# A change to a kernel

A Trainium2 kernel in Tile. Each change is traced through the code before it is run; then its result is given, and at the end why.

## The inputs

From the reference program:

~~~python
D_MODEL = 1024
BATCH = 1
SEQ = 128
DEPTH = 2
DEC_BATCH = 1
DEC_SEQ = 512
PAST_LEN = 256
GRID_W = 64
HEAD_DIM = 64
ROPE_BASE = 10000.0
Q_BLOCK = 128
NEG_INF = -1e30
MOD_CHUNKS = 6
GQA_HEADS = 4
GQA_KV_HEADS = 2
GQA_GROUP = GQA_HEADS // GQA_KV_HEADS
NA_HEADS = 4
NA_KH = 8
NA_KW = 16
DN_HEADS = 4
DN_DK = 64
DN_DV = 64
DN_CONV = 4
DN_CHUNK = 64
DN_QKV = DN_HEADS * (2 * DN_DK + DN_DV)
MLA_HEADS = 4
MLA_Q_LORA = 256
MLA_KV_LORA = 128
MLA_NOPE = 64
MLA_ROPE = 32
MLA_V = 64
MLA_SCALE = (MLA_NOPE + MLA_ROPE) ** -0.5
MIX_W = GQA_HEADS * HEAD_DIM + NA_HEADS * HEAD_DIM + DN_HEADS * DN_DV + MLA_HEADS * MLA_V
D_FF = -(-8 * D_MODEL // (3 * 256)) * 256
IN_SIZES = (GQA_HEADS * HEAD_DIM, GQA_KV_HEADS * HEAD_DIM, GQA_KV_HEADS * HEAD_DIM,
            NA_HEADS * HEAD_DIM, NA_HEADS * HEAD_DIM, NA_HEADS * HEAD_DIM,
            DN_QKV, DN_HEADS * DN_DV, 2 * DN_HEADS, 2 * DN_HEADS,
            MLA_Q_LORA, MLA_KV_LORA, MLA_ROPE)
~~~

The reference program's inputs, by name, type and shape:

~~~text
x_prompt: float32 [1, 128, 1024]
x_sample: float32 [1, 512, 1024]
cache_gqa_k: float32 [1, 2, 256, 2, 64]
cache_gqa_v: float32 [1, 2, 256, 2, 64]
cache_na_k: float32 [1, 2, 256, 4, 64]
cache_na_v: float32 [1, 2, 256, 4, 64]
state_dn: float32 [1, 2, 2, 4, 64, 64]
cache_mla_ckv: float32 [1, 2, 256, 128]
cache_mla_krope: float32 [1, 2, 256, 32]
c: float32 [1, 1024]
c_ctx: float32 [1024]
norm1_g: float32 [2, 1024]
norm2_g: float32 [2, 1024]
w_mod: float32 [2, 1024, 6144]
b_mod: float32 [2, 6144]
w_in: float32 [2, 1024, 2736]
w_out: float32 [2, 1024, 1024]
gqa_qn_g: float32 [2, 64]
gqa_kn_g: float32 [2, 64]
na_bias: float32 [2, 4, 15, 31]
dn_conv_w: float32 [2, 4, 768]
dn_a_log: float32 [2, 2, 4]
dn_dt_bias: float32 [2, 2, 4]
dn_out_g: float32 [2, 64]
mla_qn_g: float32 [2, 256]
mla_wq_up: float32 [2, 256, 384]
mla_kvn_g: float32 [2, 128]
mla_wkv_up: float32 [2, 128, 512]
ffn_w_gate: float32 [2, 1024, 2816]
ffn_w_up: float32 [2, 1024, 2816]
ffn_w_down: float32 [2, 2816, 1024]
final_g: float32 [1024]
~~~

## The kernel

This version passes the check below. Parts that the changes do not touch are left out, as marked.

~~~python
import heapq
import math
from collections import defaultdict
from contextlib import ExitStack
import numpy as np
import concourse.bass as bass
import concourse.tile as tile
from concourse import mybir
F32 = mybir.dt.float32
F32R = mybir.dt.float32r
I32 = mybir.dt.int32
AF = mybir.ActivationFunctionType
# ... lines 13 to 17 left out
KD = 8
NS = 512
NP = 128
T = NS + NP
HB = 256
SPLIT = (slice(0, HB), slice(HB, T))
L = 2
PAST = 256
# ... lines 26 to 32 left out
def _rope_tables(dim, pos_row, pos_col):
    half = dim // 4
    inv = (np.float32(10000.0) ** (-np.arange(half, dtype=np.float32) / np.float32(half))).astype(np.float32)
# ... lines 36 to 48 left out
    same = (p[:, None] // 64) == (p[None, :] // 64)
# ... lines 50 to 82 left out
def _layout(inp):
# ... lines 84 to 90 left out
    def kp(w):
# ... lines 92 to 107 left out
    wo = fm(f["w_out"])
# ... lines 109 to 154 left out
class _Event:
    def __init__(self):
        self.at = None
class _Order:
    def __init__(self, **bufs):
        self.now, self.busy, self.bufs = 0.0, defaultdict(list), dict(bufs)
        self.back, self.tasks, self.count = [], [], 0
        self.heat, self.beat = 3500.0, 0.0
    def spawn(self, gen, rank, dense=False):
        self.count += 1
        done = _Event()
        self.tasks.append([rank, self.count, gen, 0.0, done, dense])
        return done
# ... lines 168 to 171 left out
    def via(self, *ops, at=None):
        t = self.now + 0.6 if at is None else at
        for eng, us in ops:
            busy = self.busy[eng] = [b for b in self.busy[eng] if b[1] > self.now]
            for a, b in busy:
                if t + us <= a:
                    break
                t = max(t, b)
            busy.append((t, t + us))
            busy.sort()
            t += us + 0.15
        return t
    def give(self, name, n=1, at=None):
        heapq.heappush(self.back, (self.now if at is None else at, name, n))
# ... lines 186 to 191 left out
    def run(self):
        while self.tasks:
            while self.back and self.back[0][0] <= self.now:
                _, name, n = heapq.heappop(self.back)
# ... lines 196 to 228 left out
class _Banks:
    def __init__(self, **pools):
        self.pools, self.turn = pools, defaultdict(int)
    def tile(self, shape, dt, tag, name):
        self.turn[tag] += 1
        pool, real = self.pools[tag][self.turn[tag] % len(self.pools[tag])]
        return pool.tile(shape, dt, tag=real, name=name)
class _Build:
    def __init__(self, ctx, tc, A):
        self.ctx, self.tc, self.nc, self.A = ctx, tc, tc.nc, A
    def pool(self, name, bufs=1, space=None, side=None):
        st = ExitStack()
        kw = {}
        if space is not None:
            kw["space"] = space
        if side is not None:
            kw["side"] = side
        p = st.enter_context(self.tc.tile_pool(name=name, bufs=bufs, **kw))
        return p, st
    def in_turn(self, ins):
        return self.tc.keep_in_program_order(ins)
    def split(self, hi, lo, src):
        self.nc.scalar.copy(hi, src)
        self.nc.vector.tensor_tensor(out=lo, in0=src, in1=hi.bitcast(F32), op=ALU.subtract)
    def weights(self, src, shape, pool=None, bufs=2, parts=None):
        nc = self.nc
        st = self.wp.tile(shape, F32, tag="wst", name="wst", bufs=3)
        nc.sync.dma_start(out=st, in_=src)
        hi, lo = parts or [(pool or self.wp).tile(shape, F32R, tag=t, name=t, bufs=bufs) for t in ("whi", "wlo")]
        self.split(hi, lo, st)
        n = 1
        for d in shape[1:]:
            n *= d
        self.od.via(("ACT", 0.1 + n / 1200), ("DVE", 0.07 + n / 960))
        return hi, lo
# ... lines 264 to 272 left out
            ts = [tile([128, D], *(("wmd", 2) if e == 4 else ("sg", 3))) for _ in range(2)]
# ... lines 274 to 277 left out
    def put(self, oh, k, a, src, view=None):
# ... lines 279 to 285 left out
    def mm(self, out, lhsT, rhs, start=True, stop=True):
# ... lines 287 to 292 left out
        else:
            side = min(lhsT.shape[0], out.shape[0])
# ... lines 295 to 310 left out
        for _ in range(3):
# ... lines 312 to 314 left out
    def setup(self):
        nc, A, ctx = self.nc, self.A, self.ctx
        cp = self.cp = ctx.enter_context(self.tc.tile_pool(name="const", bufs=1))
        self.wp = ctx.enter_context(self.tc.tile_pool(name="wts", bufs=1))
        self.dp = ctx.enter_context(self.tc.tile_pool(name="dram", bufs=1, space=DRAM))
        cT = cp.tile([128, KD, 2], F32, name="cT")
        nc.sync.dma_start(out=cT, in_=A["cT"])
        pc = cp.tile([128, A["pcol"].shape[1]], F32, name="pcol")
# ... lines 323 to 350 left out
        self.sc = cp.tile([128, KD, 32], F32, name="sc")
# ... lines 352 to 355 left out
        self.dscr = {
# ... lines 357 to 362 left out
            "inv": self.dp.tile([L, 2, 4, 2, 2, 20, 256], F32, name="dinv"),
        }
    def modulation(self, l, groups, ps, pool, ahead, tag="w", lag=False):
        nc, od = self.nc, self.od
# ... lines 367 to 371 left out
                st = pool.tile([128, 4, 256], F32, tag="wmd", name="wmd", bufs=ahead)
# ... lines 373 to 383 left out
        for _ in range(ahead):
# ... lines 385 to 421 left out
            st = pool.tile([128, D], F32, tag="wmd", name="wmd", bufs=2)
# ... lines 423 to 436 left out
    def scales(self, l, which, ks=slice(0, KD)):
# ... lines 438 to 443 left out
    def sumsq(self, x, k, hf, pool, i=None, eng=None):
# ... lines 445 to 447 left out
        first, last = i == 0, i == KD - 1
# ... lines 449 to 457 left out
        st = self.V.tile([128, 5], F32, tag="pv", name="nst")
        tiles = [(q, t) for q in ((0, 1) if hf is None else (hf,)) for t in range((2, 3)[q])]
# ... lines 460 to 468 left out
    def bcast(self, hf, r, ps):
        rb = ps.tile([128, 512], F32, tag="rb", name="nb")
# ... lines 471 to 481 left out
        for g, a, b, _ in rb:
            nc.scalar.activation(hi[:, a:b], t[:, a:b], AF.Identity, bias=self.mods[l][:, sh + k, g:g + 1])
        for g, a, b, _ in rb:
# ... lines 485 to 495 left out
        for _, a, b, r in rb:
# ... lines 497 to 519 left out
    def fm_tile(self, src, rhs, ks, acc, w=None):
        return self.plain(self.fm_steps(src, rhs, ks, acc, w))
    def fm_steps(self, src, rhs, ks, acc, w=None, tags=("w", "w")):
        o = yield from self.fm_group([src], rhs, ks, acc, w and [w], tags)
        return o[0]
    def fm_group(self, srcs, rhs, ks, acc, ws=None, tags=("w", "w")):
        od = self.od
# ... lines 527 to 542 left out
        od = self.od
# ... lines 544 to 565 left out
    def half_steps(self, w, rhs, ks, h, acc, tag="fd"):
        od = self.od
        yield tag, 1
        o = self.half_tile(acc, tag, h)
        n = len(ks)
        for i, k in enumerate(ks):
            for c, (wt, part) in enumerate(((w[0], 0), (w[0], 1), (w[1], 0))):
                self.mm(o, wt[:, i, :], rhs(part, k)[:, SPLIT[h]], i == 0 and c == 0, i == n - 1 and c == 2)
            yield od.now
        return o
    def tm_chunk(self, srcs, h, n, pools, sink, room=None):
        od = self.od
# ... lines 578 to 587 left out
        for i, s in enumerate(srcs):
            wh, wl = self.weights(s, [128, per, n])
            for t in range(5):
                for j in range(per):
                    k = i * per + j
                    lh = [h[:, q, k, 128 * t:128 * t + 128] for q in range(2)]
                    last = t == 4 or t % fit == fit - 1
# ... lines 595 to 601 left out
        for i, (_, tag) in enumerate(pools):
            od.give(tag, at=od.via(("ACT", 0.3 * (i + 1))))
    def ta(self, dt, name, cols):
        return dt.tile([128, 1024], F32, tag="ta", name=name, bufs=3)[:, :cols]
    def conv_tile(self, l, ft, o, dt):
        nc = self.nc
        ci = self.cv.tile([128, 648], F32, tag="cv", name="convin", bufs=4)
# ... lines 609 to 614 left out
        cy = self.cv.tile([128, 648], F32, tag="cv", name="convy", bufs=4)[:, :CONV_W]
# ... lines 616 to 621 left out
        nc, od = self.nc, self.od
# ... lines 623 to 640 left out
            sp = pd.tile([128, 5, 2], F32, tag="dn", name="ssp")
# ... lines 642 to 652 left out
                tp = pd.tile([128, 8, 64], F32, tag="dn", name="tokp")
# ... lines 654 to 664 left out
    def delta_chain(self, l, h, S, dn, dt, ps, pd, first):
        nc, A, od = self.nc, self.A, self.od
        hr = lambda q, k: h[:, q, k]
# ... lines 668 to 673 left out
        def features(fts):
            evs = []
            for ft in fts:
                o = yield from self.fm_steps(A["wfm"][l, ft], hr, range(KD), ps)
# ... lines 678 to 683 left out
            st = self.cv.tile([128, 648], F32, tag="cv", name="crow", bufs=4)
# ... lines 685 to 691 left out
        S["input"].at = od.now
# ... lines 693 to 698 left out
        ev_g = od.spawn(self.gates(l, gz, dn, dt, pd), 0)
        def more(fts, when):
            for e in when:
                yield e
            ev = yield from features(fts)
            for e in ev:
                yield e
        for e in ev_k + [ev_g]:
# ... lines 707 to 709 left out
        evs = [od.spawn(self.chunk_matrices(g, qk, ev_k, dt, pd), 0) for g in range(5)]
        ev_q = od.spawn(more((0, 1), evs[:1]), 0.8, True)
        ev_v = od.spawn(more((4, 5), [S["inv"]]), 0.9, True)
        ev_m = od.spawn(self.query_matrices(qk, evs + [ev_q], pd), 0.7)
        for e in evs:
            yield e
        S["inv"].at = od.now
        rt = yield from self.inverse16(l, dt)
        yield od.spawn(self.inverse(rt, dt, pd), 0)
        for e in (ev_v, ev_m):
# ... lines 720 to 725 stand in the diff
        def prompt():
            sf = yield from self.scan(range(8, 10), None, S, dn, pd)
            nc.sync.dma_start(out=A["ost"][l], in_=sf)
            yield S["gates"]
            yield from self.delta_out(l, [(8, 10)], S, dn, pd)
        def middle():
            yield S["gates"]
            yield from self.delta_out(l, [(2, 6)], S, dn, pd)
        yield od.via(("DVE", 1.3))
        e = od.spawn(prompt(), 0.5)
        s6 = yield from self.scan(range(6), s0, S, dn, pd)
        em = od.spawn(middle(), 0.5)
        yield from self.scan(range(6, 8), s6, S, dn, pd, range(8))
        yield S["gates"]
        yield from self.delta_out(l, [(0, 2), (6, 8)], S, dn, pd)
        yield e
        yield em
    def gates(self, l, gz, dn, dt, ps):
        nc, od = self.nc, self.od
# ... lines 745 to 769 left out
        gp = ps.tile([128, 2, 2, 10, 2], F32, tag="dn", name="gp")
# ... lines 771 to 810 left out
        nc, od = self.nc, self.od
# ... lines 812 to 814 left out
        tt = dt.tile([128, 1024], F32, tag="ta", name="decay", bufs=3)
# ... lines 816 to 823 left out
        p = ps.tile([128, 512], F32, tag="dn", name="decp")
# ... lines 825 to 835 left out
        gp = ps.tile([128, 4, 64], F32, tag="dn", name="gram")
# ... lines 837 to 846 left out
        nc, od = self.nc, self.od
# ... lines 848 to 851 left out
            gp = ps.tile([128, 4, 2, 64], F32, tag="dn", name="gramq")
# ... lines 853 to 863 left out
    def inverse16(self, l, dt):
        nc, od = self.nc, self.od
# ... lines 866 to 876 left out
        X, V, W = t("ivx"), t("ivv"), t("ivw")
        S = W
# ... lines 879 to 888 left out
        for j in range(15):
            sh = [104, 2, j + 1, 15 - j]
            qs = (slice(0, 2), slice(2, 4))
# ... lines 892 to 909 left out
    def inverse(self, rt, dt, ps):
        nc, od = self.nc, self.od
# ... lines 912 to 920 left out
            return ps.tile([128, 2, n, 32], F32, tag="dn", name="invp")
# ... lines 922 to 928 left out
        def first(g, r):
# ... lines 930 to 997 left out
    def scan(self, steps, s, S, dn, ps, seen=()):
        nc, od = self.nc, self.od
# ... lines 1000 to 1006 left out
            return ps.tile(sh, F32, tag="dn", name=name)
        def halves(fn):
# ... lines 1009 to 1014 left out
        for n in steps:
# ... lines 1016 to 1020 left out
            s2 = dn.tile(sh, F32, tag="st", name="st", bufs=4)
            if s is not None:
                nc.gpsimd.tensor_tensor(out=s2, in0=s, in1=wide(self.egl, n), op=ALU.mult)
                yield "dn", 1
                ks = bank("ks")
# ... lines 1026 to 1035 left out
                qs = bank("qs")
# ... lines 1037 to 1076 left out
    def delta_out(self, l, runs, S, dn, ps):
        nc, od = self.nc, self.od
# ... lines 1079 to 1081 left out
        parts, c = [], 0
# ... lines 1083 to 1091 left out
        for _, _, O, rb in parts:
# ... lines 1093 to 1097 left out
            tp = ps.tile([128, 512], F32, tag="dn", name="otp")
# ... lines 1099 to 1119 left out
    def unit(self, score, us, n, at, ps, out):
        od = self.od
        yield "p", 1
        yield "sc", 1
        s = ps.tile([128, 1024], F32, tag="sc", name="sc")
# ... lines 1125 to 1130 left out
        pt, t = yield from self.transposed(p, n, at, ps)
        od.give("p")
        out.append((pt, dg, t))
    def transposed(self, p, n, at, ps):
        nc, od = self.nc, self.od
        pt = at.tile([128, n // 128, 128], F32, tag="pt", name="pt", bufs=3)
# ... lines 1137 to 1150 left out
    def attend(self, score, us, n, vs, put, at, ps, rank):
        nc, od = self.nc, self.od
        bank = []
        def pair(t, outs, evs, first):
# ... lines 1155 to 1158 left out
            if u == 0:
                yield "pv", 1
                bank.append(ps.tile([128, 512], F32, tag="pv", name="pvo"))
# ... lines 1162 to 1175 left out
        evs = []
        for t in range(4):
# ... lines 1178 to 1180 left out
            first = evs[-1] if t % 2 else None
# ... lines 1182 to 1188 left out
    def prompt_attention(self, q, k, v, oh, k0, kd, at, ps):
        nc, od = self.nc, self.od
# ... lines 1191 to 1207 left out
        pt, t = yield from self.transposed(p.rearrange("p a b -> p (a b)"), 512, at, ps)
# ... lines 1209 to 1211 left out
        o = ps.tile([128, 512], F32, tag="pv", name="pvo")
# ... lines 1213 to 1222 left out
        nc, A, od = self.nc, self.A, self.od
# ... lines 1224 to 1255 left out
    def gqa_operands(self, l, g, ar, ma, at, ps):
        nc, A, od = self.nc, self.A, self.od
        cs = ma.tile([128, PAST], F32, tag="gck", name="gck", bufs=1)
        for r in range(2):
            nc.sync.dma_start(out=cs[64 * r:64 * r + 64], in_=A["ckT"][l, g])
        kh, kl = [at.tile([128, 768], F32R, tag="k", name="gk", bufs=2) for _ in range(2)]
        self.split(kh[:, 0:PAST], kl[:, 0:PAST], cs)
        yield "w", 1
        tp = ps.tile([128, 512], F32, tag="w", name="gktp")
        for t in range(4):
            self.turn_over(tp[:, 128 * t:128 * t + 128], ar[:, t, 256:384])
        p = slice(64 * g, 64 * g + 64)
        for r in range(2):
            e = slice(64 * r, 64 * r + 64)
            nc.scalar.copy(kh[e, PAST:768], tp[p])
            self.sub(kl[e, PAST:768], tp[p], kh[e, PAST:768])
        od.give("w", at=od.via(("ACT", 0.6), ("DVE", 0.7)))
        qs = [at.tile([128, 512], F32R, tag="q", name="qst", bufs=2) for _ in range(2)]
        yield "w", 1
        tp = ps.tile([128, 512], F32, tag="w", name="gqtp")
        for t in range(4):
            self.turn_over(tp[:, 128 * t:128 * t + 128], ar[:, t, 128 * g:128 * g + 128])
        for j in range(2):
            p = slice(64 * j, 64 * j + 64)
            nc.scalar.copy(qs[j][0:64], tp[p])
            self.sub(qs[j][64:128], tp[p], qs[j][0:64])
# ... lines 1282 to 1299 stand in the diff
                lq = qs[j][:, 128 * t:128 * t + 128]
                for a, b in ((0, 512), (512, 768)):
                    self.mm(s[:, a:b], lq, kh[:, a:b], True, False)
                    self.mm(s[:, a:b], lq, kl[:, a:b], False, True)
            evs = self.attend(score, 0.0, 768, lambda t, v=v: [v, v], lambda t, f, g=g: self.put(oh, g, 128 * t, f),
                              at, ps, rank + g)
# ... lines 1306 to 1311 stand in the diff
            self.turn_over(tp[:, i], ar[:, 4, 128 * i:128 * i + 128])
        for j in range(2):
            p = slice(64 * j, 64 * j + 64)
            nc.scalar.copy(qp[:, j::2, :], tp[p, 0:2])
            nc.scalar.copy(kp[:, j], tp[p, 2])
        t = od.via(("ACT", 0.8))
        od.give("w", at=t)
        yield t
        yield from self.prompt_attention(qp, lambda h: kp[:, h // 2],
                                         lambda h: ar[:, 4, 384 + 64 * (h // 2):448 + 64 * (h // 2)], oh, 0, 64, at, ps)
        for e in done:
            yield e
    def after(self, evs, **bufs):
        for e in evs:
# ... lines 1326 to 1328 left out
    def mla_norm(self, l, dt, ps, S):
        nc, A, od = self.nc, self.A, self.od
        yield S["inv"]
# ... lines 1332 to 1336 left out
            cr = dt.tile([128, 480], F32, tag="mcr", name="mcr", bufs=1)
# ... lines 1338 to 1371 left out
    def mla_operands(self, l, mp, mk, mt, ats, ps, S):
        nc, A, od = self.nc, self.A, self.od
# ... lines 1374 to 1376 left out
        cq = mp.tile([128, 2, 2, T], F32R, name="mcq")
        ckv = mp.tile([128, 2, PAST + T], F32R, name="mckv")
        kr = mt.tile([128, PAST + T], F32, tag="mt", name="mkr", bufs=2)[0:32]
        nc.sync.dma_start(out=kr[:, 0:PAST], in_=A["ckrT"][l])
        nc.sync.dma_start(out=kr[:, PAST:], in_=lat[3, 0:32])
        kp = S["kp"] = mk.tile([96, 4, 128], F32, name="mkp")
        nc.scalar.copy(kp[64:96], kr[:, 768:896].unsqueeze(1).to_broadcast([32, 4, 128]))
        krs = mp.tile([64, 768], F32R, name="mkrs")
        krs = [krs[0:32], krs[32:64]]
        self.split(krs[0], krs[1], kr[:, 0:768])
        for f in range(3):
            cf = mt.tile([128, PAST + T], F32, tag="mt", name="mcf", bufs=2)
            if f < 2:
                nc.sync.dma_start(out=cf[:, 0:T], in_=lat[f])
                self.split(cq[:, 0, f], cq[:, 1, f], cf[:, 0:T])
            else:
                nc.sync.dma_start(out=cf[:, 0:PAST], in_=A["cckvT"][l])
                nc.sync.dma_start(out=cf[:, PAST:], in_=lat[f])
                self.split(ckv[:, 0], ckv[:, 1], cf)
        wq = self.weights(A["wqup"][l], [128, 2, 512])
        wkv = self.weights(A["wkvup"][l].unsqueeze(1), [128, 1, 512])
        yield od.via(("DMA", 3.0), ("ACT", 3.0), ("DVE", 1.0))
        def up_q(c):
            w = [x[:, :, 128 * c:128 * c + 128] for x in wq]
            return self.fm_steps(None, lambda q, k: cq[:, q, k], range(2), ps, w, ("fd", "w"))
        def give(t):
            od.give("fd", at=t)
            od.give("w", at=t)
        qr, qw = [mt.tile([128, PAST + T], F32, tag="mt", name="mqr", bufs=2)[:, 0:n] for n in (T, NS)]
        o = yield from up_q(2)
        nc.vector.tensor_tensor(out=qr[:, 0:HB], in0=o[0], in1=cos[:, 0, 0:HB], op=ALU.mult)
        nc.vector.tensor_tensor(out=qr[:, HB:NS], in0=o[1][:, 0:NS - HB], in1=cos[:, 0, HB:NS], op=ALU.mult)
        nc.scalar.copy(qr[:, NS:T], o[1][:, NS - HB:])
        give(od.via(("DVE", 0.8)))
        o = yield from up_q(3)
        nc.vector.tensor_tensor(out=qw[:, 0:HB], in0=o[0], in1=cos[:, 1, 0:HB], op=ALU.mult)
        nc.vector.tensor_tensor(out=qw[:, HB:NS], in0=o[1][:, 0:NS - HB], in1=cos[:, 1, HB:NS], op=ALU.mult)
        give(od.via(("DVE", 0.8)))
        nc.vector.tensor_tensor(out=qr[:, 0:NS], in0=qr[:, 0:NS], in1=qw, op=ALU.add)
        qrs = [mp.tile([128, NS], F32R, name=f"mqr{i}") for i in range(2)]
        self.split(qrs[0], qrs[1], qr[:, 0:NS])
        mv = S["mv"] = mk.tile([128, 7, 256], F32, name="mv")
        for t in range(0, 7, 2):
            n = min(2, 7 - t)
            yield "w", 1
            vp = ps.tile([128, 512], F32, tag="w", name="mvp")
            for i in range(n):
                lh = [ckv[:, j, 128 * (t + i):128 * (t + i) + 128] for j in range(2)]
                self.mm3(vp[:, 256 * i:256 * i + 256], lh, (wkv[0][:, 0, 256:512], wkv[1][:, 0, 256:512]))
            nc.scalar.copy(mv[:, t:t + n].rearrange("p a b -> p (a b)"), vp[:, 0:256 * n])
            od.give("w", at=od.via(("ACT", 0.4)))
        qp = S["qp"] = mk.tile([96, 4, 128], F32, name="mqp")
        for h in range(4):
            nc.scalar.copy(qp[64:96, h], qr[32 * h:32 * h + 32, NS:T])
        for g in range(2):
            yield "q" + str(1 - g), 4
            yield "k" + str(1 - g), 4
            o = yield from up_q(g)
            qs, ks = [], []
            for j in range(2):
                h = 2 * g + j
                p = slice(64 * j, 64 * j + 64)
                qh, ql = [ats[g][j].tile([128, 512], F32R, tag="q", name="mq", bufs=2) for _ in range(2)]
                for a, b, src in ((0, HB, o[0][p]), (HB, NS, o[1][p, 0:NS - HB])):
                    self.split(qh[0:64, a:b], ql[0:64, a:b], src)
                for dst, src in zip((qh, ql), qrs):
                    nc.gpsimd.dma_start(out=dst[64:96], in_=src[32 * h:32 * h + 32])
                nc.scalar.copy(qp[0:64, h], o[1][p, NS - HB:])
                qs.append((qh, ql))
            give(od.via(("ACT", 1.2), ("DVE", 1.4)))
            yield "fd", 1
            yield "w", 1
            kn = [ps.tile([128, 512], F32, tag=t, name="mkn")[:, :448] for t in ("fd", "w")]
            for i in range(2):
                lh = (wkv[0][:, 0, 128 * g:128 * g + 128], wkv[1][:, 0, 128 * g:128 * g + 128])
                self.mm3(kn[i], lh, (ckv[:, 0, 448 * i:448 * i + 448], ckv[:, 1, 448 * i:448 * i + 448]))
            for j in range(2):
                h = 2 * g + j
                p = slice(64 * j, 64 * j + 64)
                kh, kl = [ats[g][j].tile([128, 768], F32R, tag="k", name="mk", bufs=2) for _ in range(2)]
                self.split(kh[0:64, 0:448], kl[0:64, 0:448], kn[0][p])
                self.split(kh[0:64, 448:768], kl[0:64, 448:768], kn[1][p, 0:320])
                for dst, src in zip((kh, kl), krs):
                    nc.gpsimd.dma_start(out=dst[64:96], in_=src)
                nc.scalar.copy(kp[0:64, h], kn[1][p, 320:448])
                ks.append((kh, kl))
            t = od.via(("ACT", 1.8), ("DVE", 1.8))
            give(t)
            S["heads"].append((qs, ks, t))
            S["group"][g].at = od.now
    def mla(self, S, oh, at, ps, rank):
        od = self.od
        done = []
        for g in range(2):
            yield S["group"][g]
            qs, ks, t = S["heads"][g]
            yield t + 2.0
            v = [[S["mv"][:, t, 64 * (2 * g + j):64 * (2 * g + j) + 64] for t in range(6)] for j in range(2)]
            def score(t, j, s, qs=qs, ks=ks):
                tq = slice(128 * t, 128 * t + 128)
                for a, b in ((0, 512), (512, 768)):
                    self.mm3(s[:, a:b], [q[0:96, tq] for q in qs[j]], [k[0:96, a:b] for k in ks[j]])
            evs = self.attend(score, 0.0, 768, lambda t, v=v: v, lambda t, f, g=g: self.put(oh, 4 + g, 128 * t, f),
# ... lines 1480 to 1505 left out
    def natten(self, l, oh, np_, at, ats, ps, rank):
        nc, A, od = self.nc, self.A, self.od
        done = []
        ve = np_.tile([128, 4, 256], F32, name="nve")
        vo = np_.tile([128, 3, 256], F32, name="nvo")
        vp = np_.tile([128, 256], F32, name="nvp")
# ... lines 1512 to 1521 left out
        qp = np_.tile([64, 4, 128], F32, name="nqp")
        kp = np_.tile([64, 4, 128], F32, name="nkp")
        for g in range(2):
# ... lines 1525 to 1530 left out
            qs, ks = [], []
            yield "k" + str(1 - g), 4
            yield "q" + str(1 - g), 2
            for j in range(2):
# ... lines 1535 to 1539 left out
                kh, kl = [ats[g][j].tile([128, 768], F32R, tag="k", name="nk", bufs=2) for _ in range(2)]
# ... lines 1541 to 1558 left out
            def score(bl, j, s, qs=qs, ks=ks, tb=tb):
                k0 = (0, 64, 192, 256)[bl]
# ... lines 1561 to 1575 left out
            evs = self.attend(score, 0.35, 512, values, put, at, ps, rank + g)
# ... lines 1577 to 1589 left out
    def psum(self, name, side=None, **bufs):
        p, st = self.pool(name, space=PSUM, side=side)
        real = p.tile
        class P:
            @staticmethod
            def tile(shape, dt, tag, name):
                return real(shape, dt, tag=tag, name=name, bufs=bufs[tag])
        return P, st
    def start(self, h, x, fx, ps):
# ... lines 1599 to 1606 left out
        r, rb = [], []
        def normed(p):
            self.scales(0, 0, slice(2 * p, 2 * p + 2))
            for k in (2 * p, 2 * p + 1):
                for hf in range(2):
                    self.norm_k(0, 0, hf, k, x, rb[hf], h, fx)
        def spread():
            rb.extend((self.bcast(0, r[0][:, 0:2], ps), self.bcast(1, r[0][:, 2:5], ps)))
        self.hooked(mod, {3: lambda: r.append(self.rstd(None, fx)), 7: spread, 14: lambda: normed(0)})
        for p in (1, 2):
            normed(p)
        mod = self.modulation(0, pairs[3:], ps, md, 16, "pv")
# ... lines 1619 to 1621 left out
        os = self.hooked(self.fm_group([self.A["wfm"][0, ft] for ft in (2, 3)], lambda q, k: h[:, q, k], range(KD), ps),
                         {2: lambda: next(mod), 13: late})
        md_st.close()
        return os
    def mixer(self, l, h, h_st, x, fx, fx_st, P, W, p_side, w_side):
        nc, A = self.nc, self.A
        main, other = "left", "right"
# ... lines 1629 to 1641 stand in the diff
            r = self.rstd(1, fx)
            yield od.via(("DVE", 2.4))
            rb = self.bcast(1, r, ps)
            for k in range(KD):
                self.norm_k(l, 0, 1, k, x, rb, h, fx)
            od.via(("DVE", 8.0))
            od.via(("ACT", 8.0))
            ready.extend(od.now + 0.8 + 1.1 * (k + 1) for k in range(KD))
            S["h"].at = od.now
        def begin():
            first.extend((yield from self.by_halves([A["wfm"][l, ft] for ft in (2, 3)], hr, ps, (S["h"], ready))))
        if l:
            first = []
            od.spawn(second_half(), -1)
            od.spawn(begin(), 0, True)
# ... lines 1657 to 1667 stand in the diff
                                         lambda t, o, c=c: nc.scalar.copy(ar[:, t, 256 * c:256 * c + 256], o))
            norms.append(od.spawn(self.gqa_norm(l, ar, dn, dt, S["inv"]), -0.5))
            heads.append(od.spawn(ahead(), 0.3))
            for i in range(2):
                o = yield from self.fm_steps(A["wfm"][l, 6 + i], hr, range(KD), ps)
                for hf in range(2):
                    nc.scalar.activation(og[:, i, SPLIT[hf]], o[hf], AF.Silu)
                od.give("w", 2, od.via(("ACT", 0.8)))
            S["gates"].at = od.now + 1.0
            def sink_v(t, o):
                st = self.cv.tile([128, 648], F32, tag="cv", name="bvst", bufs=4)
                nc.scalar.copy(st[:, 0:256], o)
# ... lines 1680 to 1733 stand in the diff
            od.spawn(half_out(xp, ev_g), 7, True)
            yield e
            mp_st.close()
            np_, np_st = self.pool("na", side=other)
            stacks.append(np_st)
            yield from self.natten(l, oh, np_, at, ats, ps, 5)
            last[1].at = od.now
        wout = lambda q, k: S["oh"][k // 2][:, q, k % 2]
        def half_out(xp, ready):
            yield ready
            for e in range(KD):
                if all(t.at is not None for t in last):
                    break
                halves.append(e)
                yield "wt", 1
                w = self.weights(A["wout"][l, e, :, 0:4], [128, 4, 128], xp)
                xe = self.wp.tile([128, T], F32, tag="wst", name="xe", bufs=3)
                nc.sync.dma_start(out=xe, in_=xs[:, e])
                for hf in range(2):
                    o = yield from self.half_steps(w, wout, range(4), hf, ps)
                    self.residual(l, 2, e, {hf: o}, xe, xe)
                    od.give("fd", at=od.via(("DVE", 0.5)))
# ... lines 1756 to 1781 stand in the diff
                xe = fx.tile([128, T], F32, tag="nt", name="xe", bufs=3)
                done = 4 if e in halves else 0
                ks = range(KD - done)
# ... lines 1785 to 1799 stand in the diff
        if e == at[0]:
            self.r0 = self.rstd(hf, pool)
        if e == at[1]:
            self.rb0 = self.bcast(hf, self.r0, ps)
        if e >= at[1]:
            n = -(-KD // (KD - at[1]))
# ... lines 1806 to 1812 stand in the diff
        self.gcqs = self.cp.tile([128, L, 2], F32, name="gcqs")
        nc.vector.tensor_scalar(out=self.gcqs, in0=self.par["gcq"], scalar1=96 ** -0.5, scalar2=None, op0=ALU.mult)
        gqs = self.par["gq"][:, :, 0:64]
        nc.vector.tensor_scalar(out=gqs, in0=gqs, scalar1=0.125, scalar2=None, op0=ALU.mult)
        p_side, w_side = "left", "right"
        manual = self.tc.manual_schedule(engines={mybir.EngineType.PE})
        manual.__enter__()
        hp, h_st = self.pool("h", side="right")
        h = hp.tile([128, 2, KD, T], F32R, tag="h", name="h", bufs=1)
        fx, fx_st = self.pool("fx", side="right")
        x = fx.tile([128, KD, T], F32, name="x", tag="x")
# ... lines 1824 to 1834 stand in the diff
                g, kept = {}, {}
                last = lambda e, n=f1 - f0: self.weights(A["wd"][l, e, :, f0:f1], [128, n, 128],
                                                         parts=self.spare(e, l, gpool, n))
                for f in range(f0, f1):
                    if f == KF - 1:
                        kept.update((e, last(e)) for e in (0, 1))
                    if f == 0:
                        r = []
                        parts = [gpool.tile([128, 2, T], F32R, tag="g", name="w2", bufs=12).rearrange("p a t -> p (a t)")
                                 [:, 0:D].rearrange("p (k n) -> p k n", k=KD) for _ in range(2)]
                        gen = self.by_halves([A["wg"][l, f], A["wu"][l, f]], lambda q, k, h=h: h[:, q, k], ps,
                                             more=(A["wg"][l, 1], parts))
                        def second():
                            rb = self.bcast(1, r[0], ps)
                            for k in range(KD):
                                self.norm_k(l, 1, 1, k, x, rb, h, fx)
                        og, ou, og1 = self.hooked(gen, {8: lambda: r.append(self.rstd(1, fx)), 16: second})
# ... lines 1852 to 1856 left out
                    for q in range(2):
                        nc.scalar.activation(sg[:, SPLIT[q]], og[q], AF.Silu)
# ... lines 1859 to 1870 left out
                ks = range(f1 - f0)
# ... lines 1872 to 1879 left out
                else:
                    fn = lambda k, rb: self.out_k(k, x, rb)
                halves = (0, 1) if l + 1 < L else (1, 0)
                def steps(e, hf):
                    if e not in kept:
                        kept[e] = last(e)
                    return self.half_steps(kept[e], lambda q, k: g[k][:, q], ks, hf, ps, "w")
                def done(i, e, hf, o):
                    self.residual(l, 5, e, {hf: o}, x[:, e], x[:, e])
                    self.sumsq(x, e, hf, fx, i)
                    if hf == halves[1]:
                        if l + 1 < L:
                            nc.sync.dma_start(out=self.dscr["x"][:, e], in_=x[:, e])
                        self.ahead(i, (0, 1), fn, fx, ps, halves[0])
                two = [steps(e, halves[0]) for e in (0, 1)]
                for _ in range(len(ks)):
                    for t in two:
                        next(t)
                for e in (0, 1):
                    done(e, e, halves[0], self.plain(two[e]))
                for e in range(2, KD):
                    done(e, e, halves[0], self.plain(steps(e, halves[0])))
                kept.pop(2)
                for i, e in enumerate((6, 7, 0, 1, 3, 4, 5, 2)):
                    done(i, e, halves[1], self.plain(steps(e, halves[1])))
            g_st.close()
        rb = self.bcast(0, self.rstd(0, fx), ps)
# ... lines 1907 to 1913 stand in the diff
        h_st.close()
def _body(ctx, tc, A):
    b = _Build(ctx, tc, A)
    b.setup()
    b.run()
def kernel(**inputs):
    import concourse.bacc as bacc
    from concourse.bass_utils import run_bass_kernel_spmd
    nc = bacc.Bacc("TRN2", target_bir_lowering=False, num_devices=1)
    arrays = _layout(inputs)
    A = {}
    for name, a in arrays.items():
        A[name] = nc.dram_tensor(name, a.shape, mybir.dt.from_np(a.dtype), kind="ExternalInput").ap()
    for name, sh in _OUT.items():
        A[name] = nc.dram_tensor(name, sh, F32, kind="ExternalOutput").ap()
# ... lines 1929 to 1936 left out
    st = r["ost"].reshape(L, 2, 64, 2, 2, 64).transpose(0, 3, 4, 1, 2, 5).reshape(L, 2, 4, 64, 64)[None]
    ckv = r["ockv"].transpose(0, 2, 1)[None]
    return (y[NS:][None], y[:NS][None], gk, gv, nk, nv, st, ckv, r["okr"][None])
~~~

## The check

Each version is built for the chip and then run in the instruction-level simulator with its race detector on. The run must end, and the outputs must be finite and agree with the reference within bounds. A version can fail by a data race, a semaphore race, a deadlock, NaN or inf, wrong values, a read of memory that it has not written, or a refusal by the build. The simulator fills memory that was never written with NaN and refuses most reads of bytes that still belong to an earlier tile. Tile gives a tile its slot at its first write; tiles of one tag take their slots in the order in which the code first writes them, while other ready work may be reordered; a deadlock over slots is found when the kernel is built.

## Change 1, to the kernel above

~~~diff
--- before.py
+++ after.py
@@ -720,6 +720,7 @@
             yield e
         self.query_norms(S["ss"][0], dn, dt)
         nc.vector.tensor_tensor(out=vn, in0=vn, in1=self.nk.unsqueeze(3).to_broadcast([128, 10, 2, 64]), op=ALU.mult)
+        S["scan"].at = od.now
         S["O"] = dn.tile([128, 10, 2, 64], F32, name="dno")
         s0 = dn.tile([128, 2, 2, 64], F32, tag="st", name="st", bufs=4)
         nc.sync.dma_start(out=s0, in_=A["st0"][l])
@@ -1282,18 +1283,20 @@
         t = od.via(("ACT", 0.6), ("DVE", 1.2))
         od.give("w", at=t)
         return qs, kh, kl, t
-    def gqa(self, l, ar, first, oh, ma, at, ps, rank):
-        nc, A = self.nc, self.A
+    def gqa(self, l, ar, S, ma, at, ps, rank):
+        nc, A, oh = self.nc, self.A, S["oh"]
         nc.sync.dma_start(out=A["ogk"][l], in_=ar[:, 4, 256:384])
         nc.sync.dma_start(out=A["ogv"][l], in_=ar[:, 4, 384:512])
         od = self.od
-        qp = at.tile([64, 4, 128], F32, name="gqp")
-        kp = at.tile([64, 2, 128], F32, name="gkp")
-        cv = at.tile([128, 2, 128], F32, name="gcv")
+        cv = ma.tile([128, PAST], F32, tag="gck", name="gcv", bufs=1).rearrange("p (i d) -> p i d", i=2)
         nc.sync.dma_start(out=cv, in_=A["cv"][l])
         done = []
         for g in range(2):
-            qs, kh, kl, t = (first if g == 0 else (yield from self.gqa_operands(l, g, ar, ma, at, ps)))
+            if g == 0:
+                qs, kh, kl, t = S["first"]
+            else:
+                yield S["room"]
+                qs, kh, kl, t = yield from self.gqa_operands(l, g, ar, S["at"], S["at"], ps)
             yield t
             v = [cv[:, i, 64 * g:64 * g + 64] for i in range(2)] + [ar[:, t, 384 + 64 * g:448 + 64 * g] for t in range(4)]
             def score(t, j, s, qs=qs, kh=kh, kl=kl):
@@ -1306,6 +1309,8 @@
             done.append(od.spawn(self.after(evs, k0=2, q0=2), rank))
             if g == 0:
                 yield evs[0]
+        qp = S["at"].tile([64, 4, 128], F32, name="gqp")
+        kp = S["at"].tile([64, 2, 128], F32, name="gkp")
         yield "w", 1
         tp = ps.tile([128, 3, 128], F32, tag="w", name="gtp")
         for i in range(3):
@@ -1629,13 +1634,13 @@
         xs = self.dscr["x"] if l else A["xT"]
         V = (self.V, "pv")
         pd = _Banks(dn=[(W[0], "w"), (W[0], "w"), V])
-        ps = _Banks(w=[(P[0], "w")], pv=[V], rb=[(W[0], "w")])
+        ps = self.banks(P, W)
         hr = lambda q, k: h[:, q, k]
         if l == 0:
             first = self.start(h, x, fx, ps)
         od = self.od = _Order(w=1 if l == 0 else 5, dn=3, ta=3, cv=4, **{t: 0 for t in "sc fd pv wt p pt k0 q0 k1 q1".split()})
         S = {"heads": [], "group": [_Event(), _Event()]}
-        S.update({k: _Event() for k in ("inv", "gates", "h", "input", "back", "whole")})
+        S.update({k: _Event() for k in ("inv", "gates", "h", "input", "scan", "early", "room")})
         ready = []
         def second_half():
             yield 1.4
@@ -1657,11 +1662,11 @@
             od.run()
         fx_st.close()
         ma, ma_st = self.pool("mixa", side=main)
-        ar = ma.tile([128, 5, 512], F32, name="ar")
-        dn, dn_st = self.pool("dn", side=main)
+        ar = ma.tile([128, 5, 512], F32, tag="ar", name="ar", bufs=1)
+        dt, dt_st = self.pool("dt", side=main)
         self.cv, cv_st = self.pool("cv", side=other)
         og = S["og"] = self.cv.tile([128, 2, T], F32, name="og")
-        dt, dt_st = self.pool("dt", side=other)
+        dn, dn_st = self.pool("dn", side=other)
         def rest():
             for c in range(2):
                 yield from self.tm_chunk([A["wtma"][l, c, i] for i in range(2)], h, 256, [(ps, "w")] * 3,
@@ -1680,54 +1685,84 @@
                 nc.sync.dma_start(out=self.dscr["bv"][l, 128 * t:128 * t + 128], in_=st[:, 0:256])
             yield from self.tm_chunk([A["wtma"][l, 2, i] for i in range(2)], h, 256, [(ps, "w")] * 3, sink_v, "cv")
             for i in range(4):
-                o = yield from self.fm_steps(A["wfm"][l, 8 + i], hr, range(KD), ps)
-                yield "cv", 1
-                od.give("cv", at=od.now + 3.0)
-                st = self.cv.tile([128, 648], F32, tag="cv", name="natst", bufs=4)
-                for hf in range(2):
-                    nc.scalar.copy(st[:, SPLIT[hf]], o[hf])
-                od.give("w", 2, od.via(("ACT", 0.8)))
+                if S["early"].at is None and all(e.at is not None and e.at <= od.now for e in needed()):
+                    yield from early()
+                if S["early"].at is None:
+                    o = yield from self.fm_steps(A["wfm"][l, 8 + i], hr, range(KD), ps)
+                    yield "cv", 1
+                    od.give("cv", at=od.now + 3.0)
+                    st = self.cv.tile([128, 648], F32, tag="cv", name="natst", bufs=4)
+                    for hf in range(2):
+                        nc.scalar.copy(st[:, SPLIT[hf]], o[hf])
+                    od.give("w", 2, od.via(("ACT", 0.8)))
+                else:
+                    w = self.weights(A["wfm"][l, 8 + i], [128, KD, 128])
+                    yield "cv", 1
+                    st = self.cv.tile([128, 648], F32, tag="cv", name="natst", bufs=4)
+                    for hf in range(2):
+                        o = yield from self.half_steps(w, hr, range(KD), hf, ps)
+                        nc.scalar.copy(st[:, SPLIT[hf]], o)
+                        od.give("fd", at=od.via(("ACT", 0.5)))
+                    od.give("cv", at=od.now + 3.0)
                 nc.sync.dma_start(out=self.dscr["nat"][l, i], in_=st[:, 0:T])
+            if S["early"].at is None:
+                yield from early()
         def trickle():
             yield S["input"]
             yield from self.modulation(0, [(n,) for n in range(8, 20)], ps, self.cv, 1)
             self.scales(0, 1)
-        stacks, pools, norms, heads, last, halves = [], {}, [], [], [], []
+        stacks, pools, norms, heads, last, halves, trick = [], {}, [], [], [], [], []
+        def needed():
+            return [S["scan"]] + norms + heads + trick
+        def early():
+            for e in needed():
+                yield e
+            yield "w", 5
+            for st in (dt_st, P[1][1]):
+                st.close()
+            op, pools["oh0"] = self.pool("oh0", side=main)
+            S["oh"] = [op.tile([128, 2, 2, T], F32R, name="oh0")]
+            S["work"], pools["work"] = self.pool("work", side=main)
+            pools["sc"] = self.psum("psS", p_side, sc=1)
+            banks = P[0][0]
+            ps.pools.update(w=[(banks, "a")], fd=[(banks, "b")], pv=[(banks, "c")], sc=[(pools["sc"][0], "sc")])
+            for name, n in (("w", 1), ("fd", 1), ("pv", 1), ("sc", 1), ("p", 2), ("pt", 3)):
+                od.give(name, n)
+            heads.append(od.spawn(self.gqa(l, ar, S, ma, S["work"], ps, 1), 1))
+            S["early"].at = od.now
         def attention():
             yield chain
-            for e in norms:
-                yield e
+            yield S["early"]
             yield "dn", 3
-            for st in (dn_st, dt_st, W[1]):
+            yield "w", 1
+            for st in (dn_st, W[1]):
                 st.close()
             op, pools["oh"] = self.pool("oh", side=main)
-            oh = S["oh"] = [op.tile([128, 2, 2, T], F32R, name=f"oh{i}") for i in range(4)]
-            at, pools["at"] = self.pool("attn", side=main)
+            oh = S["oh"]
+            oh.extend(op.tile([128, 2, 2, T], F32R, name=f"oh{i}") for i in range(1, 4))
+            at = S["work"]
+            ma2, pools["at"] = self.pool("attn", side=main)
+            S["at"] = ma2
             pc, pools["pc"] = self.psum("psC", w_side, sc=1)
-            ps.pools["sc"] = [(pc, "sc")]
-            for name, n in (("pv", 1), ("sc", 1), ("p", 2), ("pt", 3)):
-                od.give(name, n)
+            ps.pools.update(w=[(P[0][0], "a"), V], sc=[(pools["sc"][0], "sc"), (pc, "sc")])
+            od.give("w", 2)
+            od.give("sc")
+            S["room"].at = od.now
             for pr in range(2):
                 self.put(oh, 2 + pr, 0, og[:, pr])
             od.via(("ACT", 3.0), ("DVE", 2.5))
-            for e in heads:
-                yield e
-            ev_g = od.spawn(self.gqa(l, ar, S["first"], oh, ma, at, ps, 1), 1)
+            ev_g = heads[-1]
             for e in evs:
                 yield e
-            yield "w", 5
-            for st in (cv_st, h_st, P[1]):
+            for st in (cv_st, h_st):
                 st.close()
-            pools["w"] = self.psum("psW", p_side, w=2)
-            pe, pe_st = self.psum("psE", p_side, sc=1, fd=1)
-            ps.pools.update(w=[(pools["w"][0], "w")], sc=[(pc, "sc"), (pe, "sc")], fd=[(pe, "fd")])
             xp, xp_st = self.pool("attm", side=other)
             k1, k1_st = self.pool("atto", side=other)
-            ats = ((xp, k1), (ma, at))
+            ats = ((xp, k1), (ma, ma2))
             mk, mk_st = self.pool("mlk", side=other)
             mp, mp_st = self.pool("mla", side=other)
-            stacks.extend([pe_st, xp_st, k1_st, mk_st])
-            for name, n in (("w", 2), ("sc", 1), ("fd", 1), ("wt", 2), ("k1", 4), ("q1", 4)):
+            stacks.extend([xp_st, k1_st, mk_st])
+            for name, n in (("wt", 2), ("k1", 4), ("q1", 4)):
                 od.give(name, n, od.now + 1.0)
             last.extend([od.spawn(self.mla(S, oh, at, ps, 3), 3), _Event()])
             e = od.spawn(self.mla_operands(l, mp, mk, xp, ats, ps, S), 1.5)
@@ -1756,26 +1791,32 @@
                 od.give("wt")
                 nc.sync.dma_start(out=self.dscr["x1"][:, e], in_=xe)
         def ahead():
-            for e in norms[1:]:
-                yield e
+            yield norms[1]
             S["first"] = yield from self.gqa_operands(l, 0, ar, ma, ma, ps)
         chain = od.spawn(self.delta_chain(l, h, S, dn, dt, ps, pd, first), 0)
         norms.append(od.spawn(self.mla_norm(l, dt, ps, S), 1.5))
         ev_r = od.spawn(rest(), 2, True)
-        evs = [ev_r] + ([od.spawn(trickle(), 0.4, True)] if l == 0 else [])
+        if l == 0:
+            trick.append(od.spawn(trickle(), 0.4, True))
+        evs = [ev_r] + trick
         od.spawn(attention(), 0)
         od.run()
         for st in stacks[::-1]:
             st.close()
         pools["at"].close()
         pools["pc"].close()
-        P, W = self.psum("psP", w_side, w=5), pools["w"]
+        pools["sc"][1].close()
+        P, W = (P[0], self.psum("psX", p_side, w=2)), self.psum("psW", w_side, w=2)
         ps = self.banks(P, W)
         hp, h_st = self.pool("h", side=other)
         h = hp.tile([128, 2, KD, T], F32R, tag="h", name="h", bufs=1)
         fx, fx_st = self.pool("fx", side=other)
         x = fx.tile([128, KD, T], F32, name="x", tag="x")
-        wo, wo_st = self.pool("wo", side=other)
+        t = ma.tile([128, 5, 512], F32R, tag="ar", name="wo", bufs=1)
+        room = [t[:, i] for i in range(5)]
+        room += [ma.tile([128, n], F32R, tag=tag, name="wo", bufs=2) for tag, n in (("k", 768), ("q", 512)) for _ in range(2)]
+        room += [S["work"].tile([128, 512], F32R, tag="pt", name="wo", bufs=3) for _ in range(3)]
+        room = [t[:, 0:512].rearrange("p (k n) -> p k n", k=4) for t in room]
         kept = {}
         for hf in range(2):
             for e in range(KD):
@@ -1785,15 +1826,15 @@
                 nc.sync.dma_start(out=xe[:, SPLIT[hf]], in_=(self.dscr["x1"] if done else xs)[:, e, SPLIT[hf]])
                 own = done and e >= 2
                 if hf == 0 or not own:
-                    keep = (wo, KD - 2) if own else (None, 2)
-                    kept[e] = self.weights(A["wout"][l, e, :, done:], [128, len(ks), 128], *keep)
+                    kept[e] = self.weights(A["wout"][l, e, :, done:], [128, len(ks), 128],
+                                           parts=[room.pop(0) for _ in range(2)] if own else None)
                 o = self.plain(self.half_steps(kept[e], lambda q, k: wout(q, k + done), ks, hf, ps, "w"))
                 self.residual(l, 2, e, {hf: o}, x[:, e], xe)
                 self.sumsq(x, e, hf, fx)
                 if hf:
                     self.ahead(e, (0, 2, 4), lambda k, rb: self.norm_k(l, 1, 0, k, x, rb, h, fx), fx, ps)
-        wo_st.close()
-        pools["oh"].close()
+        for name in ("oh", "work", "oh0"):
+            pools[name].close()
         ma_st.close()
         return hp, h, h_st, x, fx, fx_st, P, W
     def ahead(self, e, at, fn, pool, ps, hf=0):
@@ -1806,7 +1847,7 @@
             for k in range(n * (e - at[1]), min(KD, n * (e - at[1] + 1))):
                 fn(k, self.rb0)
     def banks(self, P, W):
-        return _Banks(w=[(P[0], "w")], rb=[(W[0], "w")], pv=[(self.V, "pv")])
+        return _Banks(w=[(P[0][0], t) for t in "abc"] + [(P[1][0], "w")] * 2, rb=[(W[0], "w")], pv=[(self.V, "pv")])
     def run(self):
         nc, A = self.nc, self.A
         self.od = _Order()
@@ -1824,11 +1865,10 @@
         self.sq = {}
         self.V, v_st = self.psum("psV", "left", pv=1)
         W = self.psum("psW", w_side, w=2)
-        P = self.psum("psP", p_side, w=5)
+        P = (self.psum("psP", p_side, a=1, b=1, c=1), self.psum("psX", p_side, w=2))
         ps = self.banks(P, W)
         for l in range(L):
             hp, h, h_st, x, fx, fx_st, P, W = self.mixer(l, h, h_st, x, fx, fx_st, P, W, p_side, w_side)
-            p_side, w_side = w_side, p_side
             ps = self.banks(P, W)
             gpool, g_st = self.pool("g", side="left")
             for part, (f0, f1) in enumerate(THIRDS):
@@ -1907,7 +1947,8 @@
         for k in range(KD):
             self.out_k(k, x, rb)
         manual.__exit__(None, None, None)
-        P[1].close()
+        for _, st in P[::-1]:
+            st.close()
         W[1].close()
         v_st.close()
         fx_st.close()
~~~

### Trace

1. The diff, hunk by hunk.
   - `delta_chain`: sets `S["scan"].at` before the scan.
   - `gqa`: new signature. `gcv` moves to the tag "gck" of `ma`. Group 1 waits for `S["room"]`, and its operands go to `S["at"]`. `gqp` and `gkp` move to `S["at"]` after the loop.
   - `mixer` head: `ps = self.banks(P, W)`, and new events.
   - Pools: `ar` gets a tag with `bufs=1`; `dt` goes left and `dn` right.
   - `rest`: the nat loop can run `early()` and then uses halves on "fd".
   - `early`: closes `dt` and psX; opens `oh0`, `work` and psS; remaps w, fd, pv and sc; spawns `gqa`.
   - `attention`: closes `dn` and psW; opens `oh`, `attn` and psC.
   - Tail: psX and psW reopen; the wout weights live in `ar`, k, q and pt slots.
   - `banks`: tag "w" becomes a, b, c and psX "w" twice, replacing one pool with `w=5`.
   - `run`: psP and psX replace psP `w=5`, the side swap goes, and both are closed at the end.

2. PSUM totals. Start: psV 1, psW 2, psP 3, psX 2, so 8. After `early`: V 1, psP 3, psS one [128,1024] fp32 (4096 B, 2 banks), psW 2, so 8. After `attention`: V 1, psP 3, psS 2, psC 2, so 8. The tail closes psC and psS, then opens psX 2 and psW 2: 8. On the left side V, psP, psX/psS nest in stack order, and the right side holds one pool. The count is exact.

3. SBUF stack order. Left: ma, dt; `early` closes dt, then opens oh0, work; later oh, attn. The tail closes attn ("at"), oh, work, oh0, ma: the reverse order. Right: h, cv, dn; dn closes first, then cv, h. Then xp, k1, mk, mp; mp closes before np opens, and `stacks[::-1]` closes np, mk, k1, xp. All nested. A full space sum cannot be formed, because the `dn`, `dt` and `const` contents are mostly left out.

4. Does anything use `dt` after `early`? `needed()` holds scan, both norms, `ahead` and, for l = 0, trickle. `S["scan"]` is set after `query_norms(..., dn, dt)` and after ev_v and ev_m. `scan` and `delta_out` take only `dn` and `pd`. Their parameter lists make this likely: neither is given `dt`.

5. Does `early` run with all of norms and heads present? `norms` first gets mla_norm at index 0; `rest` appends gqa_norm at 1 and `ahead` to heads before the nat loop. `yield norms[1]` is therefore gqa_norm. `heads[-1]` in `attention` is gqa, appended before `S["early"].at`. Fine.

6. Tokens over `early`. It takes "w" 5, so all five w tiles are done. It gives w 1, fd 1, pv 1, sc 1. Any later `fm_steps` needing w 2 would starve before `attention`. The rest loop switches to `half_steps` with "fd" once early is set, and the chain's features are finished. `attention` takes w 1 and dn 3, then gives w 2 for banks a and V. V was a dn bank until then, and pv now maps to c. `up_q` uses fd 1 and w 1, and `give` returns both. Consistent.

7. `gcv`: [128,256] viewed as [128,2,128], the old shape. Its slot held `gck`, whose reads in `split` precede it, and group 1's `gck` comes from `S["at"]`. `S["at"]` is set before `S["room"].at`. The k0/q0 tokens (2 per group) still stand for `ma` and `attn`, matching `ats[1]`.

8. Wout room: 5 slices of ar, 4 k/q tiles, 3 pt tiles, so 12. Own weights are e = 2..7, two parts each: 12. Each is [128,4,128] = 512 elements, cut from 512 or 768. The dtype is F32R, as `split` expects. Both half passes keep these tiles, and `own` skips the reload. No index runs out.

9. Now the bank choice. `_Banks.tile` does `self.turn[tag] += 1` and takes `self.pools[tag][self.turn[tag] % len(...)]`. Before, tag "w" had one entry, a pool with five slots, so any free slot served. Now there are five entries, and a, b, c are single-slot tags. The entry is fixed by a counter, while `_Order` only counts tokens. Question: can a token be free while the counter points at an occupied bank?

10. Run it. `tm_chunk` is called with `[(ps, "w")] * 3` and ends with `od.give(tag, ...)` once per entry, so it holds 3 tokens through both source blocks. Suppose its tiles take entries 1, 2, 3 (b, c and one psX slot). Two tokens remain. A feature group takes w 2: entries 4 and 0 (psX and a). It gives both back. The next feature group takes w 2 again: the counter says 1 and 2, b and c, while `tm_chunk` still accumulates there. The old pool would have used the two free slots.

11. Does another task really allocate during a `tm_chunk`? `rest` has rank 2. `more((0, 1), ...)` has 0.8 and `more((4, 5), ...)` 0.9, both in separate tasks, each running two `fm_steps` in turn. For l = 0 trickle adds twelve modulation groups at 0.4 on the default tag "w". `half_steps` shows the style: `yield od.now` after each k. The yields inside `tm_chunk` and `fm_group` are in left-out lines, but both are generators in the same scheduler, with tokens returned only at the end. A paused `fm_steps` of `rest` holding 2 entries gives the same trouble after three further allocations.

12. What follows from a collision? `run` enters `manual_schedule(engines={PE})`, so matmuls keep emission order. The new tile's first matmul into b needs b's slot. That slot is released only after the old tile's last matmuls and its evacuation. Those matmuls were emitted later, behind the new one in PE order. The new matmul waits for the old tile, and the old tile waits behind the new matmul: a cycle over a slot, found at build.

13. Is the rotation already harmless elsewhere? `dn` rotates over W, W, V with three tokens. That does not settle "w", whose holders have very different lifetimes: three banks over a whole chunk against two over one feature tile. In the MLP, `self.plain` emits mostly in first-in, first-out order, so rotation there meets only finished tiles.

14. Other places. `rb` keeps psW in the mixer; of its users, `start` and `second_half` come before `attention` closes W, and the tail's `ahead` comes after psW reopens. The wo tiles replace tiles whose readers are all emitted by `od.run()`. Neither gives a finding.

15. Weighing: stack order, bank totals, token sums and the 12 weight rooms close. The open risk is the counter-chosen "w" bank under interleaved tasks of unequal lifetime. It depends on left-out yield lines, but the ranks and held tokens make it likely in l = 0 already. The forecast is a slot deadlock at build. Should the interleaving never occur, the riskiest access left is the reuse of `ar`, closed by all its readers being emitted before the tail.

Verdict before the run: it deadlocks (chance of passing: 40 in 100).

### Result

The version deadlocked.

~~~text
DeadlockException: Deadlock detected!
Tile mcr_1553 (needed by I-1555, InstDMACopy from kernel.py::1345) is waiting for a slot of tag 'mcr' (without tag= or offset=, a tile's tag is its name) of pool 'dt' (bufs=1); all of that tag's slots are held by mcr_1177.
Tile kd_3120 (needed by I-3121, InstTensorTensor from kernel.py::1020) is waiting for a slot of tag 'tbk' of pool 'dn' (bufs=2); all of that tag's slots are held by kd_2841, kd_2964.
Tile wmd_1571 (needed by I-1572, InstDMACopy from kernel.py::373) is waiting for a slot of tag 'wmd' (without tag= or offset=, a tile's tag is its name) of pool 'cv' (bufs=1); all of that tag's slots are held by wmd_1356.
Tile acc_1412 (needed by I-1414, InstMatmult from kernel.py::287) is waiting for a slot of tag 'w' of pool 'psX' (bufs=2); all of that tag's slots are held by acc_1411, mpart_1143.
Tile whi_1677 (needed by I-1679, InstTensorCopy from kernel.py::251) is waiting for a slot of tag 'whi' (without tag= or offset=, a tile's tag is its name) of pool 'wts' (bufs=2); all of that tag's slots are held by whi_1407, whi_1487.
Tile wst_2347 (needed by I-2348, InstDMACopy from kernel.py::256) is waiting for a slot of tag 'wst' (without tag= or offset=, a tile's tag is its name) of pool 'wts' (bufs=3); all of that tag's slots are held by wst_1675, wst_1885, wst_2161.
If the tiles on a line above must be live at the same time, raise bufs= for their tag or give some of them another tag.
  line 1970, in kernel: with tile.TileContext(nc, schedule_with_timeline_sim=True) as tc, ExitStack() as ctx:
~~~

## Trying a fix

Step 9 found the fault, and step 12 its outcome: `acc_1412` is sent to `psX`, whose two slots `acc_1411` and `mpart_1143` hold, whatever bank is free elsewhere. Tag "w" needs one pool; the rotation over "a" and `V` in `attention` carries the same slip.

~~~diff
--- before.py
+++ after.py
@@ -1719,12 +1719,13 @@
                 yield e
             yield "w", 5
-            for st in (dt_st, P[1][1]):
+            for st in (dt_st, P[1]):
                 st.close()
             op, pools["oh0"] = self.pool("oh0", side=main)
             S["oh"] = [op.tile([128, 2, 2, T], F32R, name="oh0")]
             S["work"], pools["work"] = self.pool("work", side=main)
+            pools["bank"] = self.psum("psB", p_side, w=2, pv=1)
             pools["sc"] = self.psum("psS", p_side, sc=1)
-            banks = P[0][0]
-            ps.pools.update(w=[(banks, "a")], fd=[(banks, "b")], pv=[(banks, "c")], sc=[(pools["sc"][0], "sc")])
+            banks = pools["bank"][0]
+            ps.pools.update(w=[(banks, "w")], fd=[(banks, "w")], pv=[(banks, "pv")], sc=[(pools["sc"][0], "sc")])
             for name, n in (("w", 1), ("fd", 1), ("pv", 1), ("sc", 1), ("p", 2), ("pt", 3)):
                 od.give(name, n)
@@ -1736,4 +1737,5 @@
             yield "dn", 3
             yield "w", 1
+            yield "fd", 1
             for st in (dn_st, W[1]):
                 st.close()
@@ -1745,5 +1747,6 @@
             S["at"] = ma2
             pc, pools["pc"] = self.psum("psC", w_side, sc=1)
-            ps.pools.update(w=[(P[0][0], "a"), V], sc=[(pools["sc"][0], "sc"), (pc, "sc")])
+            ps.pools.update(fd=[V], sc=[(pools["sc"][0], "sc"), (pc, "sc")])
+            od.give("fd")
             od.give("w", 2)
             od.give("sc")
@@ -1807,5 +1810,6 @@
         pools["pc"].close()
         pools["sc"][1].close()
-        P, W = (P[0], self.psum("psX", p_side, w=2)), self.psum("psW", w_side, w=2)
+        pools["bank"][1].close()
+        P, W = self.psum("psP", p_side, w=5), self.psum("psW", w_side, w=2)
         ps = self.banks(P, W)
         hp, h_st = self.pool("h", side=other)
@@ -1848,5 +1852,5 @@
                 fn(k, self.rb0)
     def banks(self, P, W):
-        return _Banks(w=[(P[0][0], t) for t in "abc"] + [(P[1][0], "w")] * 2, rb=[(W[0], "w")], pv=[(self.V, "pv")])
+        return _Banks(w=[(P[0], "w")], rb=[(W[0], "w")], pv=[(self.V, "pv")])
     def run(self):
         nc, A = self.nc, self.A
@@ -1866,5 +1870,5 @@
         self.V, v_st = self.psum("psV", "left", pv=1)
         W = self.psum("psW", w_side, w=2)
-        P = (self.psum("psP", p_side, a=1, b=1, c=1), self.psum("psX", p_side, w=2))
+        P = self.psum("psP", p_side, w=5)
         ps = self.banks(P, W)
         for l in range(L):
@@ -1948,6 +1952,5 @@
             self.out_k(k, x, rb)
         manual.__exit__(None, None, None)
-        for _, st in P[::-1]:
-            st.close()
+        P[1].close()
         W[1].close()
         v_st.close()
~~~

Five tokens again meet five interchangeable slots. `early` holds all five before `psP` closes, so the pool swap meets only emitted work. `psB` and `psS` then fill the same five banks. Its two "w" slots serve one "w" and one "fd" token; `attention` takes both before "fd" moves to `V`. The PSUM total stays at eight. The remaining risk is a second fault the deadlock hid. Chance of passing: 75 in 100.

The patched version passed the check.

The run confirms that with one entry for "w" the deadlock is gone; the patched version was not run on a chip. It cures the fault. It gives up the three psP banks that outlived `early`: `psB` now waits for that pool's release, and `attention` also waits for "fd". Moving "fd" to `V` was not tested alone. The rotations of "dn" and "sc" have the same form but passed.

## Why change 1 failed

The rule is in `_Banks.tile` and `_Order`: a token promises one free bank among several, so the choice must land on one that is free. Five tokens allow five live tiles. If each of the message's three "w" tiles holds a token (the lines that take them are left out), at most two are left for `a`, `b` and `c`, so at least one of those banks was unclaimed. Before the change, a single five-slot entry let any free slot serve.

On a chip. The build stops while the instructions are being ordered, so no program exists and nothing reaches a chip.

The trace in hindsight. The forecast was right. Steps 9 to 12 decided it. Step 10 was an example, with `tm_chunk` as holder and bank b as the clash; the message shows psX, held by `acc_1411` and `mpart_1143`. Step 11 had named trickle's groups on "w". Steps 10 and 11 rested on left-out yields, and step 13's remark on the MLP also rests on left-out lines. The result settles that tasks interleave enough to collide. Step 6 summed tokens for the later rotation over `a` and `V` without applying the counter; the patched version removes that rotation by giving `V` to "fd".

To carry over. When one pool with several slots is split into fixed banks chosen by a rotating counter, check whether a long-lived tile of one task can still hold its bank when the counter returns. A matching token total does not show that the chosen bank is free.
